# A change to a kernel

A Trainium2 kernel in Tile for eight cores. Each change is traced through the code before it is run; then its result is given, and at the end why.

## The reference

~~~python
import jax, jax.numpy as jnp
from jax import lax
import numpy as np
D_MODEL = 1024
BATCH = 1
SEQ = 1024
DEPTH = 1
CHUNK = 64
LEFT_CHUNKS = 8
BAND = (LEFT_CHUNKS + 1) * CHUNK
ATT_HEADS = 8
ATT_HEAD_DIM = 64
ATT_WIDTH = ATT_HEADS * ATT_HEAD_DIM
MAX_REL = 128
LRU_WIDTH = D_MODEL
LRU_BLOCKS = 16
LRU_BLOCK = LRU_WIDTH // LRU_BLOCKS
CONV_WIDTH = 4
LRU_C = 8.0
D_FF = 2816
N_SUB = 3
EPS = 1e-6
PROJ_SIZES = (ATT_WIDTH, ATT_WIDTH, ATT_WIDTH, LRU_WIDTH, LRU_WIDTH, D_MODEL, D_MODEL)
PROJ_WIDTH = sum(PROJ_SIZES)
kernel_name = "hybrid_chunked_attn_rglru_macaron_block"
def rmsnorm(x, g):
    xf = x.astype(jnp.float32)
    y = xf * lax.rsqrt(jnp.mean(xf * xf, axis=-1, keepdims=True) + EPS)
    return (y * g.astype(jnp.float32)).astype(x.dtype)
def modulate(h, shift, scale):
    return h * (1 + scale[:, None, :]) + shift[:, None, :]
def swiglu(h, w_gu, w_down):
    g, u = jnp.split(h @ w_gu, 2, axis=-1)
    return (jax.nn.silu(g) * u) @ w_down
def chunked_attention(q, k, v, rel_bias):
    b, s, _ = q.shape
    nc = s // CHUNK
    q = q.reshape(b, nc, CHUNK, ATT_HEADS, ATT_HEAD_DIM)
    k = k.reshape(b, nc, CHUNK, ATT_HEADS, ATT_HEAD_DIM)
    v = v.reshape(b, nc, CHUNK, ATT_HEADS, ATT_HEAD_DIM)
    pad = ((0, 0), (LEFT_CHUNKS, 0), (0, 0), (0, 0), (0, 0))
    kp, vp = jnp.pad(k, pad), jnp.pad(v, pad)
    kb = jnp.concatenate([kp[:, j:j + nc] for j in range(LEFT_CHUNKS + 1)], axis=2)
    vb = jnp.concatenate([vp[:, j:j + nc] for j in range(LEFT_CHUNKS + 1)], axis=2)
    scores = jnp.einsum('bnqhd,bnkhd->bhnqk', q, kb).astype(jnp.float32) * (ATT_HEAD_DIM ** -0.5)
    qi = jnp.arange(CHUNK)[:, None]
    kj = jnp.arange(BAND)[None, :]
    rel = jnp.clip(qi - kj + LEFT_CHUNKS * CHUNK, -MAX_REL, MAX_REL) + MAX_REL
    bias = rel_bias.astype(jnp.float32)[:, rel]
    scores = scores + bias[None, :, None, :, :]
    valid = (jnp.arange(nc)[:, None] - LEFT_CHUNKS + jnp.arange(BAND)[None, :] // CHUNK) >= 0
    scores = jnp.where(valid[None, None, :, None, :], scores, jnp.finfo(jnp.float32).min)
    p = jax.nn.softmax(scores, axis=-1).astype(v.dtype)
    out = jnp.einsum('bhnqk,bnkhd->bnqhd', p, vb)
    return out.reshape(b, s, ATT_WIDTH)
def causal_depthwise_conv(x, w, bias):
    rhs = w[:, None, :]
    y = lax.conv_general_dilated(x, rhs, window_strides=(1,), padding=[(CONV_WIDTH - 1, 0)],
                                 dimension_numbers=('NWC', 'WIO', 'NWC'),
                                 feature_group_count=x.shape[-1])
    return y + bias
def block_diag_linear(x, w, bias):
    b, s, _ = x.shape
    xb = x.reshape(b, s, LRU_BLOCKS, LRU_BLOCK)
    return jnp.einsum('bsnk,nkj->bsnj', xb, w).reshape(b, s, LRU_WIDTH) + bias
def rg_lru(x, w_a, b_a, w_x, b_x, lam):
    r = jax.nn.sigmoid(block_diag_linear(x, w_a, b_a).astype(jnp.float32))
    i = jax.nn.sigmoid(block_diag_linear(x, w_x, b_x).astype(jnp.float32))
    log_a = -LRU_C * r * jax.nn.softplus(-lam.astype(jnp.float32))
    a = jnp.exp(log_a)
    mult = jnp.sqrt(-jnp.expm1(2.0 * log_a))
    u = mult * (i * x.astype(jnp.float32))
    def combine(left, right):
        a1, b1 = left
        a2, b2 = right
        return a1 * a2, a2 * b1 + b2
    _, h = lax.associative_scan(combine, (a, u), axis=1)
    return h.astype(x.dtype)
def mixer(h, w_in, rel_bias, conv_w, conv_b, lru_wa, lru_ba, lru_wx, lru_bx, lru_lambda,
          w_att_o, w_rec_o, w_out):
    proj = h @ w_in
    idx = [int(v) for v in np.cumsum(PROJ_SIZES)[:-1]]
    q, k, v, xr, yr, g_att, g_rec = jnp.split(proj, idx, axis=-1)
    att = chunked_attention(q, k, v, rel_bias) @ w_att_o
    xr = causal_depthwise_conv(xr, conv_w, conv_b)
    rec = (rg_lru(xr, lru_wa, lru_ba, lru_wx, lru_bx, lru_lambda) * jax.nn.gelu(yr)) @ w_rec_o
    merged = jax.nn.sigmoid(g_att) * att + jax.nn.sigmoid(g_rec) * rec
    return merged @ w_out
def sandwich(x, fn, g_pre, g_post, shift, scale, gate, res_w):
    h = modulate(rmsnorm(x, g_pre), shift, scale)
    y = rmsnorm(fn(h), g_post)
    return x + res_w * gate[:, None, :] * y
def setup_float32(seed: int = 0) -> dict:
    key = jax.random.key(0)
    ks = jax.random.split(key, 24)
    L, D, F, W = DEPTH, D_MODEL, D_FF, LRU_WIDTH
    nrm = lambda k, shape, fan_in: jax.random.normal(k, shape, jnp.float32) * (fan_in ** -0.5)
    u = jax.random.uniform(ks[20], (L, W), jnp.float32, 0.9, 0.999)
    p = u ** (1.0 / LRU_C)
    lam = jnp.log(p) - jnp.log1p(-p)
    return {
        "x": jax.random.normal(ks[0], (BATCH, SEQ, D), jnp.float32),
        "c": jax.random.normal(ks[1], (BATCH, D), jnp.float32),
        "w_ada": nrm(ks[2], (L, D, N_SUB * 3 * D), D) * 0.5,
        "b_ada": 0.02 * jax.random.normal(ks[3], (L, N_SUB * 3 * D), jnp.float32),
        "norm_pre": 1.0 + 0.05 * jax.random.normal(ks[4], (L, N_SUB, D), jnp.float32),
        "norm_post": 1.0 + 0.05 * jax.random.normal(ks[5], (L, N_SUB, D), jnp.float32),
        "ffn1_w_gu": nrm(ks[6], (L, D, 2 * F), D),
        "ffn1_w_down": nrm(ks[7], (L, F, D), F),
        "w_in": nrm(ks[8], (L, D, PROJ_WIDTH), D),
        "rel_bias": 0.5 * jax.random.normal(ks[9], (L, ATT_HEADS, 2 * MAX_REL + 1), jnp.float32),
        "conv_w": nrm(ks[10], (L, CONV_WIDTH, W), CONV_WIDTH),
        "conv_b": 0.02 * jax.random.normal(ks[11], (L, W), jnp.float32),
        "lru_wa": nrm(ks[12], (L, LRU_BLOCKS, LRU_BLOCK, LRU_BLOCK), LRU_BLOCK),
        "lru_ba": 0.02 * jax.random.normal(ks[13], (L, W), jnp.float32),
        "lru_wx": nrm(ks[14], (L, LRU_BLOCKS, LRU_BLOCK, LRU_BLOCK), LRU_BLOCK),
        "lru_bx": 0.02 * jax.random.normal(ks[15], (L, W), jnp.float32),
        "lru_lambda": lam,
        "w_att_o": nrm(ks[16], (L, ATT_WIDTH, D), ATT_WIDTH),
        "w_rec_o": nrm(ks[17], (L, W, D), W),
        "w_out": nrm(ks[18], (L, D, D), D),
        "ffn2_w_gu": nrm(ks[19], (L, D, 2 * F), D),
        "ffn2_w_down": nrm(ks[21], (L, F, D), F),
    }
def reference_float32(x, c, w_ada, b_ada, norm_pre, norm_post, ffn1_w_gu, ffn1_w_down, w_in, rel_bias,
              conv_w, conv_b, lru_wa, lru_ba, lru_wx, lru_bx, lru_lambda, w_att_o, w_rec_o,
              w_out, ffn2_w_gu, ffn2_w_down):
    b = x.shape[0]
    c_act = jax.nn.silu(c)
    for l in range(DEPTH):
        mod = (c_act @ w_ada[l] + b_ada[l]).reshape(b, N_SUB, 3, D_MODEL)
        ffn1 = lambda h: swiglu(h, ffn1_w_gu[l], ffn1_w_down[l])
        mix = lambda h: mixer(h, w_in[l], rel_bias[l], conv_w[l], conv_b[l], lru_wa[l], lru_ba[l],
                              lru_wx[l], lru_bx[l], lru_lambda[l], w_att_o[l], w_rec_o[l], w_out[l])
        ffn2 = lambda h: swiglu(h, ffn2_w_gu[l], ffn2_w_down[l])
        x = sandwich(x, ffn1, norm_pre[l, 0], norm_post[l, 0], mod[:, 0, 0], mod[:, 0, 1], mod[:, 0, 2], 0.5)
        x = sandwich(x, mix, norm_pre[l, 1], norm_post[l, 1], mod[:, 1, 0], mod[:, 1, 1], mod[:, 1, 2], 1.0)
        x = sandwich(x, ffn2, norm_pre[l, 2], norm_post[l, 2], mod[:, 2, 0], mod[:, 2, 1], mod[:, 2, 2], 0.5)
    return x
_drawn_inputs = setup_float32
def setup_float32(seed=0):
    import zlib
    import numpy as np
    out = dict(_drawn_inputs(seed))
    spreads = {}
    factors = {'norm_post': 3.156, 'rel_bias': 3.193, 'conv_b': 3.043, 'lru_ba': 26.935, 'lru_bx': 8.0}
    for name, (base, spread) in spreads.items():
        noise = np.random.default_rng([zlib.crc32(name.encode()), seed]).standard_normal(out[name].shape)
        drawn = base * np.exp(spread * noise) if base else spread * noise
        out[name] = __import__('jax').numpy.asarray(drawn.astype(out[name].dtype))
    for name, factor in factors.items():
        out[name] = (out[name] * factor).astype(out[name].dtype)
    return out
def setup_inputs():
    return {k: jnp.asarray(v).astype(jnp.bfloat16) for k, v in setup_float32(0).items()}
def reference(**inputs):
    out = reference_float32(**{k: v.astype(jnp.float32) for k, v in inputs.items()})
    return jax.tree.map(lambda v: v.astype(jnp.bfloat16), out)
~~~

## The kernel

This version passes the check below. Parts that the changes do not touch are left out, as marked.

~~~python
import concourse.bass as bass
from concourse import mybir
BF = mybir.dt.bfloat16
F32 = mybir.dt.float32
ACTF = mybir.ActivationFunctionType
ALU = mybir.AluOpType
AX = mybir.AxisListType
EIGHT = ("core_a", "core_b", "hbm")
D = 1024
DFF = 2816
FL = DFF // 8
EPS = 1e-6
# ... lines 13 to 24 left out
        "lru_bx": (None, EIGHT),
        "lru_lambda": (None, EIGHT),
    }
def kernel(tc, ins, outs):
    nc = tc.nc
    out = outs[0]
    GROUP = [list(range(8))]
    pid = nc.sync.partition_id()
    from contextlib import ExitStack
    with ExitStack() as es:
        P = lambda name, bufs=1, **k: es.enter_context(tc.sbuf_pool(name=name, bufs=bufs, **k))
        dst = P("dst")
        cst = P("cst")
        wts = P("wts")
        reg = P("reg")
        work = P("work", 2)
        psum = es.enter_context(tc.psum_pool(name="mm", bufs=4))
        psum2 = es.enter_context(tc.psum_pool(name="mm2", bufs=2))
        es.enter_context(tc.manual_schedule(engines={mybir.EngineType.PE}))
        hta = dst.tile([128, 8, 8, 128], BF, name="hta")
        htb = dst.tile([128, 8, 8, 128], BF, name="htb")
        ract = dst.tile([128, 22, 128], BF, name="ract")
        rrec = dst.tile([128, 8, 128], BF, name="rrec")
        rg = dst.tile([128, 8, 256], BF, name="rg")
        ratt = dst.tile([128, 4, 128], BF, name="ratt")
        rmod0 = dst.tile([128, 8, 16], F32, name="rmod0")
        rmod1 = dst.tile([128, 8, 56], F32, name="rmod1")
        def after(dma, *insts):
# ... lines 53 to 58 stand in the diff
        nc.scalar.dma_start(out=ccol[:], in_=ins["c"][0].rearrange("(p o) -> p o", o=1))
        rb = cst.tile([1, 257], BF, name="rb")
        rflip = cst.tile([128, 2], BF, name="rflip")
        ada = wts.tile([128, 9216], BF, name="ada", tag="A")
        nc.sync.dma_start(out=ada[:, 0:2048], in_=ins["w_ada"][0][:, 0:2048])
        vrow = cst.tile([128, 128], BF, name="vrow")
        nc.scalar.dma_start(out=vrow[0:72, :], in_=ins["b_ada"][0].rearrange("(j p) -> j p", p=128))
        nc.scalar.dma_start(out=vrow[72:96, :], in_=ins["norm_pre"][0].rearrange("s (j p) -> (s j) p", p=128))
        def load_gu(name):
            g = wts.tile([128, 8, FL], BF, name=name + "g", tag="wg")
# ... lines 69 to 83 stand in the diff
        winb = wts.tile([128, 8, 320], BF, name="winb")
        win = ins["w_in"][0]
        def load_win(dst_ap, base, n):
            d = nc.sync.dma_start(out=dst_ap, in_=win[:, bass.ds(pid * n + base, n)].rearrange("(k p) f -> p k f", p=128))
            after(d, lastac)
        def load_mixer():
            load_win(wina[:, :, 128:256], 1536, 128)
            load_win(wina[:, :, 0:64], 0, 64)
            load_win(wina[:, :, 64:128], 512, 64)
            load_win(wina[:, :, 256:384], 2560, 128)
            load_win(winb[:, :, 0:64], 1024, 64)
            load_win(winb[:, :, 64:192], 3584, 128)
            load_win(winb[:, :, 192:320], 4608, 128)
        ident = cst.tile([128, 128], BF, name="ident")
        anti = cst.tile([128, 128], BF, name="anti")
        halfi = cst.tile([128, 128], BF, name="halfi")
        ones = cst.tile([128, 128], BF, name="ones")
        nhalf = cst.tile([128, 1], F32, name="nhalf")
        warm = cst.tile([128, 1], F32, name="warm")
        nc.vector.memset(nhalf[:], -0.5)
        nc.scalar.activation(out=warm[:], in_=nhalf[:], func=ACTF.Silu)
        nc.vector.memset(ident[:], 0.0)
        nc.vector.memset(ones[:], 1.0)
        nc.vector.memset(anti[:], 0.0)
        nc.vector.memset(halfi[:], 0.0)
        for t, v, pat, base in ((ident, 1.0, -1, 0), (anti, 1.0, 1, -127), (halfi, 0.5, -1, 0)):
            nc.gpsimd.affine_select(out=t[:], in_=t[:], compare_op=ALU.not_equal, fill=v, base=base,
                                    pattern=[[pat, 128]], channel_multiplier=1)
# ... lines 112 to 114 left out
        def load_small():
            nc.sync.dma_start(out=rflip[:], in_=ins["rel_bias"][0, 0, 0:256].rearrange("(a p) -> p a", p=128))
            nc.sync.dma_start(out=rb[:], in_=ins["rel_bias"][0])
            nc.sync.dma_start(out=vrow2[0:4, :], in_=ins["conv_w"][0])
            for i, n in enumerate(["conv_b", "lru_ba", "lru_bx", "lru_lambda"]):
                nc.sync.dma_start(out=vrow2[4 + i:5 + i, :], in_=ins[n][:, :])
            nc.gpsimd.memset(wab[:], 0.0)
            nc.gpsimd.memset(wxb[:], 0.0)
            for b in range(2):
                s = slice(64 * b, 64 * b + 64)
                nc.sync.dma_start(out=wab[s, s], in_=ins["lru_wa"][0, b])
                nc.sync.dma_start(out=wxb[s, s], in_=ins["lru_wx"][0, b])
        def position_bias():
# ... lines 128 to 135 left out
            hankel = bass.AP(tensor=rdram, offset=0, ap=[[1, 128], [1, 640]])
            nc.sync.dma_start(out=bh[:], in_=hankel)
        es.enter_context(tc.collective(
            replica_groups=GROUP,
            shared_outs=[hta[:], htb[:], ract[:], rrec[:], rg[:], ratt[:], rmod0[:], rmod1[:]],
# ... lines 141 to 144 left out
        def send(dst_ap, src_ap, acq, **kw):
            s = next(semi)
            inc = cc.remote_dma_broadcast_einops(dst_ap, src_ap, remote_sem=s, **kw)
            cc.wait_inc(s, inc, acquire=[acq])
        def rsqrt(ms):
            r = work.tile([128, 1], F32, name="rstd")
            nc.gpsimd.tensor_tensor(out=r[:], in0=ms, in1=nhalf[:], op=ALU.pow)
            return r
        PIECES = (0, 1, 2, 3)
        def keep_warm(n):
            pw = psum2.tile([128, 512], F32, name="pw", tag="ps")
            for i in range(n):
                nc.tensor.matmul(pw[:], lhsT=ident[:], rhs=xb0[:, 0:512], start=True, stop=True)
        def transposes(srcs, scl, shf, hsrc, ht):
            last = []
            for n, j in enumerate(PIECES):
                pt = psum.tile([128, 2, 128], F32, name="ptn", tag="mm")
                for k in range(2):
                    kk = 2 * j + k
                    for i, (xs, dg) in enumerate(srcs):
                        nc.tensor.matmul(pt[:, k, :], lhsT=xs[:, kk * 128:(kk + 1) * 128], rhs=dg[:], start=(i == 0), stop=(i == len(srcs) - 1))
                if scl is None:
                    eng = nc.scalar.copy if n % 2 else nc.vector.tensor_copy
                    last.append(eng(out=hsrc[:, 2 * j:2 * j + 2, :], in_=pt[:]))
                else:
                    for k in range(2):
# ... lines 171 to 173 left out
                        if n % 2:
                            last.append(nc.scalar.activation(out=o, in_=pt[:, k, :], func=ACTF.Identity, scale=sc, bias=sf))
                        else:
                            last.append(nc.vector.tensor_scalar(out=o, in0=pt[:, k, :], scalar1=sc, scalar2=sf, op0=ALU.mult, op1=ALU.add))
                dv = ht[:, :, 2 * j:2 * j + 2, :]
                send(dv.rearrange("p r k t -> p r (k t)"), hsrc[:, 2 * j:2 * j + 2, :].rearrange("p k t -> p (k t)"), dv,
                     repeat="R p f -> S p R f")
            return last
        cact = cst.tile([128, 1], BF, name="cact")
        nc.scalar.activation(out=cact[:], in_=ccol[:], func=ACTF.Silu)
        hs0 = work.tile([128, 8, 128], BF, name="hs", tag="hs", bufs=1)
        junk = work.tile([128, 1024], BF, name="junk", tag="junk", bufs=1)
        ss0 = cst.tile([128, 1], F32, name="ss0")
        nc.scalar.activation(out=junk[:], in_=xb0[:], func=ACTF.Square, accum_out=ss0[:])
        sxx = cst.tile([128, 1], F32, name="sxx0")
        nc.vector.tensor_scalar(out=sxx[:], in0=ss0[:], scalar1=1.0 / D, scalar2=EPS, op0=ALU.mult, op1=ALU.add)
        r0 = rsqrt(sxx[:])
        dg0 = work.tile([128, 128], BF, name="dgn")
        nc.vector.tensor_scalar_mul(out=dg0[:], in0=ident[:], scalar1=r0[:])
        def ada_piece(j0, j1, rm):
            n = j1 - j0
            pm = psum.tile([128, n], F32, name="pm", tag="mm")
            for j in range(n):
                nc.tensor.matmul(pm[:, j:j + 1], lhsT=ada[:, (j0 + j) * 128:(j0 + j + 1) * 128], rhs=cact[:], start=True, stop=True)
            sm = cst.tile([128, n], F32, name=f"sm{j0}")
            cp = nc.vector.tensor_copy(out=sm[:], in_=pm[:])
            send(rm[:], sm[:], rm[:], repeat="R p f -> S p R f")
# ... lines 201 to 206 stand in the diff
        def bulk1():
            d = nc.sync.dma_start(out=ada[:, 2048:9216], in_=ins["w_ada"][0][:, 2048:9216])
            after(d, *arrived)
            load_small()
            return load_down("ffn1_w_down", *arrived)
        wreco = wts.tile([128, 8, 1024], BF, name="wreco")
        watto = wts.tile([128, 4, 1024], BF, name="watto")
        pvec = psum.tile([128, 128], F32, name="pvec", tag="mm")
        nc.tensor.matmul(pvec[:, 0:120], lhsT=vrow[0:120, :], rhs=ident[0:120, 0:120], start=True, stop=True)
        vec = cst.tile([128, 128], F32, name="vec")
        nc.vector.tensor_copy(out=vec[:, 0:120], in_=pvec[:, 0:120])
        def mod_finish(j0, j1, rm):
            nc.vector.tensor_reduce(out=mod[:, j0:j1], in_=rm[:].rearrange("p r j -> p j r"), axis=AX.X, op=ALU.add)
            nc.vector.tensor_add(out=mod[:, j0:j1], in0=mod[:, j0:j1], in1=vec[:, j0:j1])
        scl = [scl0] + [cst.tile([128, 8], F32, name=f"scl{s}") for s in (1, 2)]
        gcol = [cst.tile([128, 8], F32, name=f"gcol{s}") for s in range(3)]
        grow = [cst.tile([128, 1024], BF, name=f"grow{s}") for s in range(3)]
        shf = [mod[:, 24 * s:24 * s + 8] for s in range(3)]
        def mk_scl(s):
            nc.vector.scalar_tensor_tensor(out=scl[s][:], in0=mod[:, 24 * s + 8:24 * s + 16], scalar=1.0,
                                           in1=vec[:, 72 + 8 * s:80 + 8 * s], op0=ALU.add, op1=ALU.mult)
        def mk_gate(s):
            nc.vector.scalar_tensor_tensor(out=gcol[s][:], in0=mod[:, 24 * s + 16:24 * s + 24], scalar=(0.5, 1.0, 0.5)[s],
                                           in1=vec[:, 96 + 8 * s:104 + 8 * s], op0=ALU.mult, op1=ALU.mult)
            dgg = work.tile([128, 8, 128], BF, name="dgg", tag="junk", bufs=1)
            nc.vector.tensor_tensor(out=dgg[:], in0=ident[:].unsqueeze(1).to_broadcast([128, 8, 128]),
                                    in1=gcol[s][:].unsqueeze(2).to_broadcast([128, 8, 128]), op=ALU.mult)
            pb = psum2.tile([128, 1024], F32, name="pb", tag="ps")
            for h in range(2):
                nc.tensor.matmul(pb[:, h * 512:(h + 1) * 512], lhsT=ones[:], rhs=dgg[:, 4 * h:4 * h + 4, :], start=True, stop=True)
            nc.scalar.copy(out=grow[s][:], in_=pb[:])
        mod_finish(0, 16, rmod0)
        mk_scl(0)
        for k in range(8):
                v = hta[:, :, k, :]
                i = nc.vector.tensor_scalar(out=v, in0=v, scalar1=scl[0][:, k:k + 1], scalar2=shf[0][:, k:k + 1], op0=ALU.mult, op1=ALU.add)
                if k == 0:
                    arrived.append(i)
        wd1 = bulk1()
        dcw = cst.tile([128, 4, 128], BF, name="dcw")
        hba = cst.tile([128, 2], F32, name="hba")
        sp = cst.tile([128, 1], F32, name="sp")
        ch = cst.tile([128, 1], F32, name="ch")
        nch = cst.tile([128, 1], F32, name="nch")
        def lru_vectors():
            pvec = psum.tile([128, 128], F32, name="pvec", tag="mm")
            nc.tensor.matmul(pvec[:, 0:8], lhsT=vrow2[:], rhs=ident[0:8, 0:8], start=True, stop=True)
            nc.vector.tensor_copy(out=vec[:, 120:128], in_=pvec[:, 0:8])
            for j in range(4):
                nc.vector.tensor_scalar_mul(out=dcw[:, j, :], in0=ident[:], scalar1=vec[:, 120 + j:121 + j])
            nc.vector.tensor_scalar_mul(out=hba[:], in0=vec[:, 125:127], scalar1=0.5)
            nc.scalar.activation(out=sp[:], in_=vec[:, 127:128], func=ACTF.Softplus, scale=-1.0)
# ... lines 259 to 265 stand in the diff
                m = (t1 - t0) * 16
# ... lines 267 to 277 stand in the diff
                    nc.scalar.activation(out=sg[0:m, :], in_=pg[h][0:m, :], func=ACTF.Silu)
                    la = nc.vector.tensor_tensor(out=ac[0:m, h * 512:(h + 1) * 512], in0=pu[0:m, h, :], in1=sg[0:m, :], op=ALU.mult)
                dv = ract[:, t0:t1, :]
                send(dv, ac[0:m].rearrange("p (s f) -> p s f", s=8), dv, rearrange="R (t q) S f -> S (R q) t f", sizes=dict(q=16))
            return la
        def ffn_down(wd, hook=None):
            py = [psum.tile([128, 512], F32, name="py", tag="mm") for _ in range(2)]
            for i, (t0, t1, h) in enumerate(((0, 8, 0), (8, 16, 0), (0, 16, 1), (16, 22, 0), (16, 22, 1))):
                for t in range(t0, t1):
                    nc.tensor.matmul(py[h][:], lhsT=ract[:, t, :], rhs=wd[:, t, h * 512:(h + 1) * 512], start=(t == 0), stop=(t == 21))
                if hook is not None:
                    hook(i)
            return py
        def norm_chain(py, s, x_f, x_b, sxx, xname, final=False):
            ssy = work.tile([128, 2], F32, name="ssy", bufs=1)
            syy = work.tile([128, 2], F32, name="syy", bufs=1)
            sxy = work.tile([128, 2], F32, name="sxy", bufs=1)
            yg = work.tile([128, 1024], BF, name="yg", bufs=1)
            sy0 = work.tile([128, 1], F32, name="sy0", bufs=1)
            hcs = [slice(h * 512, (h + 1) * 512) for h in range(2)]
            def sq_y(h):
                junk = work.tile([128, 512], BF, name="junka", tag="junka")
                nc.scalar.activation(out=junk[:], in_=py[h][:], func=ACTF.Square, accum_out=ssy[:, h:h + 1])
            def gated(h):
                return nc.vector.tensor_tensor(out=yg[:, hcs[h]], in0=py[h][:], in1=grow[s][:, hcs[h]], op=ALU.mult)
            def cross(h):
                junk = work.tile([128, 512], BF, name="junkv", tag="junkv")
                nc.vector.scalar_tensor_tensor(out=junk[:], in0=yg[:, hcs[h]], scalar=2.0 / D, in1=x_b[:, hcs[h]],
                                               op0=ALU.mult, op1=ALU.mult, accum_out=sxy[:, h:h + 1])
            def sq_yg(h):
                junk = work.tile([128, 512], BF, name="junka", tag="junka")
                nc.scalar.activation(out=junk[:], in_=yg[:, hcs[h]], func=ACTF.Square, accum_out=syy[:, h:h + 1])
# ... lines 310 to 315 left out
                for h in range(2):
                    cross(h)
                    sq_yg(h)
            ms = work.tile([128, 1], F32, name="ms")
            nc.vector.tensor_scalar(out=ms[:], in0=ssy[:, 1:2], scalar1=sy0[:], scalar2=1.0 / D, op0=ALU.add, op1=ALU.mult)
            r = rsqrt(ms[:])
            if final:
                x3 = work.tile([128, 1024], BF, name=xname, tag="junk", bufs=1)
                for h in range(2):
                    hc = slice(h * 512, (h + 1) * 512)
                    nc.vector.scalar_tensor_tensor(out=x3[:, hc], in0=yg[:, hc], scalar=r[:], in1=x_f[:, hc], op0=ALU.mult, op1=ALU.add)
                return x3
            s2 = work.tile([128, 2], F32, name="s2", bufs=1)
            nc.vector.tensor_scalar(out=s2[:, 0:1], in0=syy[:, 0:1], scalar1=syy[:, 1:2], scalar2=1.0 / D, op0=ALU.add, op1=ALU.mult)
            nc.vector.tensor_add(out=s2[:, 1:2], in0=sxy[:, 0:1], in1=sxy[:, 1:2])
            t1 = work.tile([128, 1], F32, name="t1", bufs=1)
            nc.vector.tensor_scalar(out=t1[:], in0=s2[:, 0:1], scalar1=r[:], scalar2=s2[:, 1:2], op0=ALU.mult, op1=ALU.add)
            sxn = cst.tile([128, 1], F32, name="sx" + xname)
            nc.vector.tensor_scalar(out=sxn[:], in0=t1[:], scalar1=r[:], scalar2=sxx[:], op0=ALU.mult, op1=ALU.add)
            r2 = rsqrt(sxn[:])
            dga = work.tile([128, 128], BF, name="dgna")
            dgb = work.tile([128, 128], BF, name="dgnb")
            nc.vector.tensor_scalar(out=dga[:], in0=ident[:], scalar1=r[:], scalar2=r2[:], op0=ALU.mult, op1=ALU.mult)
            nc.vector.tensor_scalar_mul(out=dgb[:], in0=ident[:], scalar1=r2[:])
            return yg, r, [(yg, dga), (x_b, dgb)], sxn
        def mod_rest():
            ada_piece(16, 72, rmod1)
# ... lines 343 to 351 stand in the diff
        mk_scl(1)
        mk_scl(2)
        py1 = ffn_down(wd1, gates)
        wout = wts.tile([128, 8, 1024], BF, name="wout", tag="A")
        yg1, rr1, srcs, sxx1 = norm_chain(py1, 0, xb0, xb0, sxx, "x1")
        keep_warm(14)
        hs1 = work.tile([128, 8, 128], BF, name="hs", tag="hs", bufs=1)
        last1 = transposes(srcs, scl[1], shf[1], hs1, htb)
        x1 = cst.tile([128, 1024], F32, name="x1")
        after(nc.scalar.activation(out=warm[:], in_=nhalf[:], func=ACTF.Gelu_apprx_tanh), *last1)
        i = nc.vector.scalar_tensor_tensor(out=x1[:], in0=yg1[:], scalar=rr1[:], in1=xb0[:], op0=ALU.mult, op1=ALU.add)
# ... lines 363 to 369 stand in the diff
            after(i, *last1)
        for r, c in ((slice(64, 128), slice(576, 640)), (slice(0, 64), slice(0, 64))):
            after(nc.vector.memset(bh[r, c], NEG), *last1)
        off = [0]
        def rt(shape, dt, name, nbuf=1):
            sz = 1
            for v in shape[1:]:
                sz *= v
            sz *= 4 if dt == F32 else 2
            sz = -(-sz // 32) * 32
            t = [reg.tile(shape, dt, name=f"{name}{i}", offset=off[0] + i * sz) for i in range(nbuf)]
            off[0] += sz * nbuf
            assert off[0] <= 22 * 2048, off[0]
            return t[0] if nbuf == 1 else t
        xrp = rt([128, 1028], BF, "xrp")
# ... lines 385 to 391 stand in the diff
        gy = rt([128, 1024], BF, "gy")
        rec = rt([128, 1024], BF, "rec")
        qk = rt([128, 1024], BF, "qk")
        kp = rt([128, 1024], BF, "kp")
        vv = rt([128, 8, 128], BF, "vv")
        gs = rt([128, 8, 256], BF, "gs")
        ats = rt([64, 8, 128], BF, "ats")
        pe = rt([128, 640], BF, "pe", 2)
        pT = rt([128, 5, 128], BF, "pT", 2)
        after(nc.vector.memset(xrp[:, 0:4], 0.0), *last1)
        after(nc.vector.memset(kp[64:128, :], 0.0), *last1)
        after(nc.vector.memset(vv[:, :, 64:128], 0.0), *last1)
        keep_warm(8)
        pxr = [psum.tile([128, 512], F32, name="pxr", tag="mm") for _ in range(2)]
        pqk = [psum.tile([128, 512], F32, name="pqk", tag="mm") for _ in range(2)]
        pyr = psum2.tile([128, 2, 512], F32, name="pyr", tag="ps")
        for k in range(8):
# ... lines 409 to 417 stand in the diff
            nc.vector.tensor_copy(out=kp[0:64, hs], in_=pqk[h][64:128, :])
        nc.scalar.activation(out=gy[:], in_=pyr[:].rearrange("p h f -> p (h f)"), func=ACTF.Gelu_apprx_tanh)
        def vproj(R):
            pv = psum.tile([128, 320], F32, name="pv", tag="mm")
# ... lines 422 to 428 stand in the diff
            nk = nb * 128
            j0 = (b0 - (R - 4)) * 128
            ps = psum2.tile([128, 640], F32, name="ps", tag="ps")
            for a, b in ((0, min(nk, 512)), (512, nk)):
                if b <= a:
                    continue
                nc.tensor.matmul(ps[:, a:b], lhsT=qk[:, R * 128:(R + 1) * 128], rhs=kp[:, b0 * 128 + a:b0 * 128 + b], start=True, stop=False)
                nc.tensor.matmul(ps[:, a:b], lhsT=anti[:], rhs=bh[:, j0 + a:j0 + b], start=False, stop=True)
# ... lines 437 to 448 stand in the diff
                if b <= a:
                    continue
                ptp = psum.tile([128, 4, 128], F32, name="ptp", tag="mm")
                for kb in range(a, b):
                    nc.tensor.matmul(ptp[:, kb - a, :], lhsT=pe[R % 2][:, kb * 128:(kb + 1) * 128], rhs=dg[:], start=True, stop=True)
                if a == 0:
                    nc.scalar.copy(out=pT[R % 2][:, a:b, :], in_=ptp[:, 0:b - a, :])
                else:
                    nc.vector.tensor_copy(out=pT[R % 2][:, a:b, :], in_=ptp[:, 0:b - a, :])
        def pvmul(R):
            b0, nb = span(R)
            po = psum.tile([128, 128], F32, name="po", tag="mm")
            for kb in range(nb):
                nc.tensor.matmul(po[:], lhsT=vv[:, b0 + kb, :], rhs=pT[R % 2][:, kb, :], start=(kb == 0), stop=(kb == nb - 1))
            nc.vector.tensor_copy(out=ats[:, R, :], in_=po[0:64, :])
        vproj(0)
        for h in range(2):
            pc = psum.tile([128, 512], F32, name="pc", tag="mm")
# ... lines 467 to 501 stand in the diff
        send(ratt[:], ats[:], ratt[:], rearrange="R (t q) S f -> S (R q) t f", sizes=dict(q=16))
        nc.scalar.activation(out=warm[:], in_=su7[:], func=ACTF.Silu)
        prec = psum2.tile([128, 2, 512], F32, name="prec", tag="ps")
        m12 = [work.tile([128, 1024], BF, name=f"m{i}", bufs=1) for i in range(2)]
        for h in range(2):
            for k in range(8):
                nc.tensor.matmul(prec[:, h, :], lhsT=rrec[:, k, :], rhs=wreco[:, k, h * 512:(h + 1) * 512], start=(k == 0), stop=(k == 7))
        g4 = lambda ap: ap.rearrange("p (r f) -> p r f", r=4)
        for h in range(2):
            nc.vector.scalar_tensor_tensor(out=g4(m12[0][:, h * 512:(h + 1) * 512]), in0=rg[:, 4 * h:4 * h + 4, 128:256], scalar=1.0,
                                           in1=g4(prec[:, h, :]), op0=ALU.add, op1=ALU.mult)
        mgT = work.tile([128, 8, 128], BF, name="mgT", bufs=1)
        for h in range(2):
            pa = psum.tile([128, 512], F32, name="pa", tag="mm")
            for t in range(4):
                nc.tensor.matmul(pa[:], lhsT=ratt[:, t, :], rhs=watto[:, t, h * 512:(h + 1) * 512], start=(t == 0), stop=(t == 3))
            nc.vector.scalar_tensor_tensor(out=g4(m12[1][:, h * 512:(h + 1) * 512]), in0=rg[:, 4 * h:4 * h + 4, 0:128], scalar=1.0,
                                           in1=g4(pa[:]), op0=ALU.add, op1=ALU.mult)
        for h in range(2):
            pt = psum.tile([128, 4, 128], F32, name="ptm", tag="mm")
            for k in range(4):
                kk = 4 * h + k
                for i in range(2):
                    nc.tensor.matmul(pt[:, k, :], lhsT=m12[i][:, kk * 128:(kk + 1) * 128], rhs=halfi[:], start=(i == 0), stop=(i == 1))
            nc.vector.tensor_copy(out=mgT[:, 4 * h:4 * h + 2, :], in_=pt[:, 0:2, :])
            nc.scalar.copy(out=mgT[:, 4 * h + 2:4 * h + 4, :], in_=pt[:, 2:4, :])
        py2 = [psum.tile([128, 512], F32, name="py2", tag="mm") for _ in range(2)]
        for k0, h in ((0, 0), (0, 1), (4, 0), (4, 1)):
            for k in range(k0, k0 + 4):
                nc.tensor.matmul(py2[h][:], lhsT=mgT[:, k, :], rhs=wout[:, k, h * 512:(h + 1) * 512], start=(k == 0), stop=(k == 7))
        yg2, rr2, srcs, sxx2 = norm_chain(py2, 1, x1, x1b, sxx1, "x2")
        keep_warm(14)
        hs2 = work.tile([128, 8, 128], BF, name="hs", tag="hs", bufs=1)
        last2 = transposes(srcs, scl[2], shf[2], hs2, hta)
        x2 = cst.tile([128, 1024], F32, name="x2")
# ... lines 537 to 543 stand in the diff
        for h in range(2):
            o3 = htb[:, 4 * h:4 * h + 4].rearrange("p r k t -> p (r k t)").rearrange("p (r f) -> p r f", r=8)
            send(o3, x3[:, h * 512:(h + 1) * 512], o3, repeat="R p f -> S p R f")
            nc.sync.dma_start(out=ov[:, :, h * 512:(h + 1) * 512], in_=o3)
~~~

## The check

Each version is built for the chip and then run in the instruction-level simulator with its race detector on. The run must end, and the outputs must be finite and agree with the reference within bounds. A version can fail by a data race, a semaphore race, a deadlock, NaN or inf, wrong values, a read of memory that it has not written, or a refusal by the build. The simulator fills memory that was never written with NaN and refuses most reads of bytes that still belong to an earlier tile. Tile gives a tile its slot at its first write; tiles of one tag take their slots in the order in which the code first writes them, while other ready work may be reordered; a deadlock over slots is found when the kernel is built. The race detector takes semaphore waits and drains, with what follows from them, as order. Queue order serves between TensorE's matmuls and transposes, except in the row-tile case below; on another engine it does not order a compute instruction's write after an earlier compute instruction's read, whatever the distance. It also counts as data races, when nothing orders them, two engines on one PSUM bank and 32-partition quadrant, reads included; two matmuls from different row tiles of one tiling mode into one bank and quadrant; and two Pool instructions in which different Q7 cores both read or both write the same 16 partitions, the cores being counted from each operand's start partition. A wait on an engine's compute instruction covers its earlier compute instructions. Most reads of SBUF or PSUM bytes last written under another tensor's name are refused, padding included.

## Change 1, to the kernel above

~~~diff
--- before.py
+++ after.py
@@ -53,6 +53,10 @@
             for i in insts:
                 tc.add_manual_dep(dma.ins, i.ins.name, mybir.DependencyInfo(mybir.DependencyClass.Sync, mybir.DependencyReason.DATA),
                                   reason="load behind the exchange")
+        def behind(inst, prev):
+            tc.add_manual_dep(inst.ins, prev.ins.name, mybir.DependencyInfo(mybir.DependencyClass.NoSync, mybir.DependencyReason.DATA),
+                              reason="issue order")
+            return inst
         xb0 = cst.tile([128, 1024], BF, name="xb0")
         nc.sync.dma_start(out=xb0[:], in_=ins["x"][0])
         ccol = cst.tile([128, 1], BF, name="ccol")
@@ -69,15 +73,15 @@
             u = wts.tile([128, 8, FL], BF, name=name + "u", tag="wu")
             src = ins[name][0]
             d = nc.sync.dma_start(out=g[:], in_=src[:, bass.ds(pid * FL, FL)].rearrange("(k p) f -> p k f", p=128))
-            d2 = nc.sync.dma_start(out=u[:], in_=src[:, bass.ds(pid * FL + DFF, FL)].rearrange("(k p) f -> p k f", p=128))
-            return g, u, (d, d2)
+            second = lambda: nc.sync.dma_start(out=u[:], in_=src[:, bass.ds(pid * FL + DFF, FL)].rearrange("(k p) f -> p k f", p=128))
+            return g, u, d, second
         def load_down(name, *behind):
             t = reg.tile([128, 22, 1024], BF, name=name, offset=0)
             src = ins[name][0].rearrange("(R t q) d -> t R q d", t=22, q=16)
             for a in range(22):
                 after(nc.sync.dma_start(out=t[:, a, :], in_=src[a]), *behind)
             return t
-        wg1, wu1, _ = load_gu("ffn1_w_gu")
+        wg1, wu1, _, load_u1 = load_gu("ffn1_w_gu")
         nc.scalar.dma_start(out=vrow[96:120, :], in_=ins["norm_post"][0].rearrange("s (j p) -> (s j) p", p=128))
         vrow2 = cst.tile([8, 128], BF, name="vrow2")
         wina = wts.tile([128, 8, 384], BF, name="wina")
@@ -201,6 +205,7 @@
             return cp
         smc = ada_piece(0, 16, rmod0)
         last0 = transposes([(xb0, dg0)], None, None, hs0, hta)
+        after(load_u1(), *last0)
         mod = cst.tile([128, 72], F32, name="mod")
         scl0 = cst.tile([128, 8], F32, name="scl0")
         arrived = []
@@ -259,7 +264,7 @@
             nc.vector.tensor_scalar_mul(out=ch[:], in0=sp[:], scalar1=-4.0)
             nc.vector.tensor_scalar_mul(out=nch[:], in0=sp[:], scalar1=4.0)
         TS = ((0, 8), (8, 16), (16, 22))
-        def ffn_up(ht, wg, wu, hook=None):
+        def ffn_up(ht, wg, wu, hook=None, g_first=False):
             for i, (t0, t1) in enumerate(TS):
                 if i == 2 and hook is not None:
                     hook()
@@ -267,11 +272,16 @@
                 cs = slice(t0 * 16, t1 * 16)
                 pg = [psum.tile([128, 512], F32, name="pg", tag="mm") for _ in range(2)]
                 pu = psum2.tile([128, 2, 512], F32, name="pu", tag="ps")
-                for k in range(8):
-                    for h in range(2):
-                        nc.tensor.matmul(pg[h][0:m, :], lhsT=wg[:, k, cs], rhs=ht[:, 4 * h:4 * h + 4, k, :], start=(k == 0), stop=(k == 7))
-                    for h in range(2):
-                        nc.tensor.matmul(pu[0:m, h, :], lhsT=wu[:, k, cs], rhs=ht[:, 4 * h:4 * h + 4, k, :], start=(k == 0), stop=(k == 7))
+                gm = lambda k: [nc.tensor.matmul(pg[h][0:m, :], lhsT=wg[:, k, cs], rhs=ht[:, 4 * h:4 * h + 4, k, :], start=(k == 0), stop=(k == 7)) for h in range(2)]
+                um = lambda k: [nc.tensor.matmul(pu[0:m, h, :], lhsT=wu[:, k, cs], rhs=ht[:, 4 * h:4 * h + 4, k, :], start=(k == 0), stop=(k == 7)) for h in range(2)]
+                if i == 0 and g_first:
+                    for f in (gm, um):
+                        for k in range(8):
+                            f(k)
+                else:
+                    for k in range(8):
+                        gm(k)
+                        um(k)
                 ac = work.tile([128, 1024], BF, name="ac")
                 for h in range(2):
                     sg = work.tile([128, 512], BF, name="sg")
@@ -343,9 +353,9 @@
             lru_vectors()
             position_bias()
         def gates(i):
-            if i < 3:
-                mk_gate(i)
-        lastac = ffn_up(hta, wg1, wu1, mod_rest)
+            if i in (1, 2):
+                mk_gate(i - 1)
+        lastac = ffn_up(hta, wg1, wu1, mod_rest, g_first=True)
         load_mixer()
         after(nc.sync.dma_start(out=watto[:], in_=ins["w_att_o"][0].rearrange("(p t) d -> p t d", t=4)), lastac)
         mod_finish(16, 72, rmod1)
@@ -363,7 +373,8 @@
         after(i, *last1)
         x1b = work.tile([128, 1024], BF, name="xbf", bufs=1)
         nc.vector.tensor_copy(out=x1b[:], in_=x1[:])
-        wg2, wu2, d = load_gu("ffn2_w_gu")
+        wg2, wu2, d, load_u2 = load_gu("ffn2_w_gu")
+        d = (d, load_u2())
         d = (nc.sync.dma_start(out=wreco[:], in_=ins["w_rec_o"][0].rearrange("(k p) d -> p k d", p=128)),) + d + (
             nc.sync.dma_start(out=wout[:], in_=ins["w_out"][0].rearrange("(k p) d -> p k d", p=128)),)
         for i in d:
@@ -385,7 +396,6 @@
         xc = rt([128, 1024], BF, "xc")
         tr = rt([128, 1024], F32, "tr")
         aa = rt([128, 1024], F32, "aa")
-        th = rt([128, 1024], BF, "th")
         ti = rt([128, 1024], BF, "ti")
         sq = rt([128, 1024], BF, "sq")
         bb = rt([128, 1024], BF, "bb")
@@ -409,9 +419,8 @@
             for lo, pp in ((128, (pxr[0][:], pxr[1][:])), (0, (pqk[0][:], pqk[1][:])), (256, (pyr[:, 0, :], pyr[:, 1, :]))):
                 for h in range(2):
                     nc.tensor.matmul(pp[h], lhsT=wina[:, k, lo:lo + 128], rhs=htb[:, 4 * h:4 * h + 4, k, :], start=(k == 0), stop=(k == 7))
-        for h in range(2):
-            hs = slice(h * 512, (h + 1) * 512)
-            nc.vector.tensor_copy(out=xrp[:, 4 + h * 512:516 + h * 512], in_=pxr[h][:])
+        nc.vector.tensor_copy(out=xrp[:, 4:516], in_=pxr[0][:])
+        nc.scalar.copy(out=xrp[:, 516:1028], in_=pxr[1][:])
         for h in range(2):
             hs = slice(h * 512, (h + 1) * 512)
             nc.scalar.activation(out=qk[:, hs], in_=pqk[h][:], func=ACTF.Copy, scale=0.125)
@@ -422,7 +431,7 @@
             for k in range(8):
                 nc.tensor.matmul(pv[:], lhsT=htb[:, R, k, :], rhs=winb[:, k, :], start=(k == 0), stop=(k == 7))
             nc.vector.tensor_copy(out=vv[:, R, 0:64], in_=pv[:, 0:64].rearrange("p (q t) -> p t q", t=4))
-            nc.scalar.activation(out=gs[:, R, :], in_=pv[:, 64:320], func=ACTF.Tanh, scale=0.5)
+            return nc.scalar.activation(out=gs[:, R, :], in_=pv[:, 64:320], func=ACTF.Tanh, scale=0.5)
         span = lambda R: (max(0, R - 4), R + 1 - max(0, R - 4))
         def scores(R):
             b0, nb = span(R)
@@ -437,12 +446,12 @@
             nm = work.tile([128, 1], F32, name="nm")
             nc.vector.reduce_max(out=nm[:], in_=ps[:, 0:nk], axis=AX.X, negate=True)
             su = work.tile([128, 1], F32, name="su")
-            nc.scalar.activation(out=pe[R % 2][:, 0:nk], in_=ps[:, 0:nk], func=ACTF.Exp, bias=nm[:], accum_out=su[:])
+            ex = nc.scalar.activation(out=pe[R % 2][:, 0:nk], in_=ps[:, 0:nk], func=ACTF.Exp, bias=nm[:], accum_out=su[:])
             ri = work.tile([128, 1], F32, name="ri")
             nc.vector.reciprocal(out=ri[:], in_=su[:])
             dg = work.tile([128, 128], BF, name="dga")
             nc.vector.tensor_scalar_mul(out=dg[:], in0=ident[:], scalar1=ri[:])
-            return dg, su
+            return dg, su, ex
         def ptrans(R, dg):
             b0, nb = span(R)
             for a, b in ((0, min(nb, 4)), (4, nb)):
@@ -467,35 +476,48 @@
             for j in range(4):
                 nc.tensor.matmul(pc[:], lhsT=dcw[:, j, :], rhs=xrp[:, h * 512 + 1 + j:h * 512 + 513 + j], start=(j == 0), stop=(j == 3))
             nc.vector.tensor_scalar_add(out=xc[:, h * 512:(h + 1) * 512], in0=pc[:], scalar1=vec[:, 124:125])
-        vproj(1)
+        dgs = {}
+        dgs[0], _, ex0 = scores(0)
+        t1 = vproj(1)
+        last = []
         for h in range(2):
             hs = slice(h * 512, (h + 1) * 512)
             for w, o, b in ((wab, tr, 0), (wxb, ti, 1)):
                 pr = psum.tile([128, 512], F32, name="pr", tag="mm")
                 nc.tensor.matmul(pr[:], lhsT=w[:], rhs=xc[:, hs], start=True, stop=True)
-                nc.scalar.activation(out=o[:, hs], in_=pr[:], func=ACTF.Tanh, scale=0.5, bias=hba[:, b:b + 1])
-        dgs = {0: scores(0)[0]}
-        nc.scalar.activation(out=th[:], in_=tr[:], func=ACTF.Tanh, scale=nch[:], bias=nch[:])
-        nc.scalar.activation(out=aa[:], in_=tr[:], func=ACTF.Exp, scale=ch[:], bias=ch[:])
-        nc.vector.scalar_tensor_tensor(out=xc[:], in0=ti[:], scalar=1.0, in1=xc[:], op0=ALU.add, op1=ALU.mult)
-        nc.gpsimd.tensor_tensor(out=tr[:], in0=aa[:], in1=aa[:], op=ALU.mult)
-        nc.vector.scalar_tensor_tensor(out=tr[:], in0=tr[:], scalar=1.0, in1=th[:], op0=ALU.add, op1=ALU.mult)
-        nc.scalar.activation(out=sq[:], in_=tr[:], func=ACTF.Sqrt, scale=0.25)
-        nc.gpsimd.tensor_tensor(out=bb[:], in0=sq[:], in1=xc[:], op=ALU.mult)
+                behind(nc.scalar.activation(out=o[:, hs], in_=pr[:], func=ACTF.Tanh, scale=0.5, bias=hba[:, b:b + 1]), t1)
+        dgs[1], _, ex1 = scores(1)
         for h in range(2):
             hs = slice(h * 512, (h + 1) * 512)
-            nc.vector.tensor_tensor_scan(out=tr[:, hs], data0=aa[:, hs], data1=bb[:, hs], initial=tr[:, 511:512] if h else 0.0, op0=ALU.mult, op1=ALU.add)
-            nc.gpsimd.tensor_tensor(out=rec[:, hs], in0=tr[:, hs], in1=gy[:, hs], op=ALU.mult)
-        send(rrec[:], rec[:].rearrange("p (s f) -> p s f", s=8), rrec[:], rearrange="R p S f -> S p R f")
-        prec = None
+            nc.scalar.activation(out=aa[:, hs], in_=tr[:, hs], func=ACTF.Tanh, scale=nch[:], bias=nch[:])
+        root = nc.scalar.activation(out=sq[:], in_=aa[:], func=ACTF.Sqrt)
+        pre = nc.scalar.activation(out=warm[:], in_=nhalf[:], func=ACTF.Exp)
+        for i in (pre, ex0, ex1):
+            behind(i, root)
+        for R in (2, 3, 4):
+            behind(vproj(R), pre)
+        for h in range(2):
+            hs = slice(h * 512, (h + 1) * 512)
+            nc.vector.scalar_tensor_tensor(out=xc[:, hs], in0=ti[:, hs], scalar=1.0, in1=xc[:, hs], op0=ALU.add, op1=ALU.mult)
+            nc.vector.tensor_scalar_add(out=tr[:, hs], in0=aa[:, hs], scalar1=1.0)
+            nc.vector.reciprocal(out=tr[:, hs], in_=tr[:, hs])
+            nc.vector.tensor_scalar(out=aa[:, hs], in0=tr[:, hs], scalar1=2.0, scalar2=-1.0, op0=ALU.mult, op1=ALU.add)
+            nc.gpsimd.tensor_tensor(out=xc[:, hs], in0=xc[:, hs], in1=sq[:, hs], op=ALU.mult)
+            nc.gpsimd.tensor_tensor(out=bb[:, hs], in0=tr[:, hs], in1=xc[:, hs], op=ALU.mult)
         for R in range(8):
-            if R + 1 < 8:
-                dgs[R + 1], su7 = scores(R + 1)
+            ptrans(R, dgs[R])
             if R + 2 < 8:
-                vproj(R + 2)
-                if R + 2 == 7:
-                    send(rg[:], gs[:], rg[:], rearrange="R p S f -> S p R f")
-            ptrans(R, dgs[R])
+                dgs[R + 2], su7, _ = scores(R + 2)
+            if R < 2:
+                hs = slice(R * 512, (R + 1) * 512)
+                nc.vector.tensor_tensor_scan(out=tr[:, hs], data0=aa[:, hs], data1=bb[:, hs], initial=tr[:, 511:512] if R else 0.0, op0=ALU.mult, op1=ALU.add)
+                nc.gpsimd.tensor_tensor(out=rec[:, hs], in0=tr[:, hs], in1=gy[:, hs], op=ALU.mult)
+            if R == 2:
+                send(rrec[:], rec[:].rearrange("p (s f) -> p s f", s=8), rrec[:], rearrange="R p S f -> S p R f")
+            if R + 5 < 8:
+                vproj(R + 5)
+            if R == 3:
+                send(rg[:], gs[:], rg[:], rearrange="R p S f -> S p R f")
             if R >= 1:
                 pvmul(R - 1)
         pvmul(7)
@@ -537,7 +559,7 @@
         after(nc.vector.scalar_tensor_tensor(out=x2[:], in0=yg2[:], scalar=rr2[:], in1=x1[:], op0=ALU.mult, op1=ALU.add), *last2)
         wd2 = load_down("ffn2_w_down", *last2)
         keep_warm(7)
-        ffn_up(hta, wg2, wu2)
+        ffn_up(hta, wg2, wu2, lambda: mk_gate(2))
         py3 = ffn_down(wd2)
         x3 = norm_chain(py3, 2, x2, None, None, "x3", final=True)
         ov = out[0].rearrange("(r p) d -> p r d", p=128)
~~~

### Trace

1. Hunks in order.
 - `behind` adds a NoSync edge, which is scheduling order only.
 - `load_gu` returns one DMA and a `second` callable. The ffn1 half `wu1` is now loaded by `after(load_u1(), *last0)`.
 - `ffn_up` gains `g_first`: in the first trip all `gm` matmuls come before all `um` matmuls. It touches tags "mm" and "ps".
 - `gates` fires at i = 1, 2, and `mk_gate(2)` moves into the second `ffn_up` as its hook.
 - ffn2 loads: the tuple `d` is rebuilt.
 - `th` leaves the `reg` pool.
 - `xrp` is evacuated half by DVE and half by ACT.
 - `vproj` and `scores` return an instruction.
 - The RG-LRU gate math is rewritten over `aa`, `tr`, `sq`, `xc`, `bb`. The attention loop is pipelined two ahead, and the scans and sends move inside it.

2. `load_u1`: who writes `wu1` before `um(0)`? The DMA from `second` fills `u[:]` whole, [128, 8, 352], and is traced before `ffn_up(hta, wg1, wu1, ...)`. Its wait targets `last0`, the four evacuations of `transposes`, none of which needs `wu1`. No cycle, no unwritten read. For ffn2, `d = (d, load_u2())` is a pair, and `(wreco,) + d + (wout,)` is a flat tuple of four DMAs, so the following `for i in d` still works. Tag "wu" passes from `wu1` to `wu2` after the first FFN's last matmul.

3. `g_first`: pg[0] and pg[1] are separate "mm" tiles of one bank each, and `pu` covers two banks. Each group runs k = 0 (`start`) to k = 7 (`stop`). In trip 0 the order is 16 gm then 16 um; in trips 1 and 2 it is alternating as before. The groups share no bank, so no `start` clears another group's bits. Closed by the tile shapes.

4. Gates: `ffn_down(wd1, gates)` has i = 0..4, so i = 1 makes `grow[0]` and i = 2 makes `grow[1]`. `norm_chain(py1, 0, ...)` reads `grow[0]` afterwards, and `norm_chain(py2, 1, ...)` reads `grow[1]`. `grow[2]` is made at i = 2 of the second `ffn_up`, before `norm_chain(py3, 2, ...)`. There `pb` takes a "ps" slot after two `pu` tiles; the first `pu` is released by its `tensor_tensor` reads, traced earlier. `dgg` shares tag "junk" with `x3`, which comes later. Closed.

5. `xrp`: DVE writes columns 4..515 and ACT 516..1027. The source banks are different tiles, pxr[0] and pxr[1]. Columns 0..3 come from the memset. The conv at h = 0, j = 3 reads 4..515, and at h = 1, j = 3 reads 516..1027, all written. ACT may read PSUM and write bf16 to SBUF.

6. Can the `behind` edges deadlock with the PE's fixed order? `ex0` and `ex1` wait for `root`, holding both "ps" slots. `root` reads `aa`, which reads `tr`, filled from the four `pr` matmuls. On the PE those stand after `vproj(1)` and before `scores(1)`. `scores(1)` takes the slot freed by `pyr` or `pw`, whose users are the `gy` activation and the warm matmuls, neither behind `root`. The third "ps" tile is first written by `scores(2)`, after `ptrans(0)`. The `pr` tanhs wait for `t1`, which reads the earlier `pv`. `vproj(2..4)` hold three "mm" slots until `pre` has been issued, and `pre` needs only `root`. No path leads from `root` back to `ex0`. These edges point from an earlier traced instruction to a later one. Scheduling happens on leaving the context, so an acyclic graph should be schedulable.

7. Loop slots. At R = 0: `ptrans(0, dgs[0])`, then `scores(2)` rewrites pe[0] and takes the first "dga" slot, both just used by `ptrans(0)`; next the scan of half 0 and `vproj(5)`. At R = 1: `ptrans(1)`, `scores(3)`, scan of half 1, `vproj(6)`, `pvmul(0)`. At R = 2: `ptrans(2)` rewrites pT[0] after `pvmul(0)` read it; `rrec` is sent with both `rec` halves written; `vproj(7)` fills gs[7]. At R = 3: `rg` is sent with gs 0..7 complete. At R = 5: `scores(7)` sets `su7`. At R = 7: `ptrans(7)`, `pvmul(6)`, then `pvmul(7)` after the loop. The send order rrec, rg, ratt is kept, so `semi` is consumed in the same order and number.

8. In-place buffers: `root` reads all of `aa` before the DVE overwrites `aa[:, hs]`; that is ACT against DVE, and Tile tracks the tile access. Each half of `tr` is overwritten by `tensor_scalar_add` only after its own tanh reads it. The Pool multiply into `bb` reads `tr` before the scan rewrites it, again a tracked dependency. Pool operands are all SBUF, with every operand on the same 128 partitions. Is Sqrt fed a negative? `tr` >= -1 gives nch*tr + nch >= 0, hence tanh >= 0. Each buffer is written before it is read.

9. Does the new algebra give the reference decay? The reference has log_a = -8 · r · softplus(-lam). The code has sp = Softplus(-lam) and `tr` = tanh(z/2), so r = (1 + tr)/2 and L = -log_a = 4·sp·(1 + tr). The old code matched: `ch` = -4·sp and `aa` = exp(ch·tr + ch) = exp(-L) = a.

10. New lines: `aa = Tanh(scale=nch, bias=nch)` gives t = tanh(nch·(1 + tr)). Then `tr = 1/(1 + t)` and `aa = 2·tr - 1` = (1 - t)/(1 + t). For t = tanh(y) that is exp(-2y). To be a = exp(-L), y must be L/2 = 2·sp·(1 + tr), so `nch` must be 2·sp. The diff leaves, as context, `nc.vector.tensor_scalar_mul(out=nch[:], in0=sp[:], scalar1=4.0)`. So y = L, and the scan's decay is exp(-2L) = a².

11. Does another factor cancel it? `hba` is 0.5 times the bias and the tanh scale is 0.5, which only forms tanh(z/2). The wab weights are loaded unscaled. The input term is bb = (1 + ti)·x·sqrt(t)/(1 + t). With 1 + ti = 2i it equals i·x·2·sqrt(t)/(1 + t) = i·x·sqrt(1 - e^(-4L)), that is sqrt(1 - a⁴) instead of sqrt(1 - a²). The error is consistent in both terms, as if LRU_C were 16. Nothing cancels it.

12. Size: setup makes softplus(-lam) = -ln(u)/8 with u in 0.9..0.999, so a = u^r. For u = 0.95, r = 0.5: a = 0.975 but the kernel uses 0.95, and the input factor goes from 0.22 to 0.31. For white input the two recurrences correlate by sqrt((1-a²)(1-a⁴))/(1-a³), about 0.94, a relative error of about one third in `rec`. `rec` enters `merged` through `m12[0]`, and the mixer output is normalised and scaled by norm_post of about 3.16. The error therefore reaches the output at far more than bf16 rounding. All values stay finite: 0 <= a² <= 1.

13. Weighing. The slot, order and ownership checks closed; the least sure is the scheduler's handling of the edges to later traced instructions in step 6. The certain fault is the unchanged `scalar1=4.0` for `nch`, which doubles the decay exponent on every schedule. The forecast is a run that ends with finite outputs that disagree with the reference.

Verdict before the run: it gives wrong values (chance of passing: 4 in 100).

### Result

The version gave wrong values.

~~~text
AssertionError: relative error 1.297074e-01 > 2e-2
assert 0.1297074132931786 < 0.02
~~~

## Trying a fix

Step 10 found it: the kept `scalar1=4.0` for `nch` doubles the exponent under the new tanh form, so the scan decays by a². That is the likely source of the relative error 1.297074e-01 against the bound 2e-2. The repair must supply 2·sp.

~~~diff
--- before.py
+++ after.py
@@ -263,5 +263,5 @@
             nc.scalar.activation(out=sp[:], in_=vec[:, 127:128], func=ACTF.Softplus, scale=-1.0)
             nc.vector.tensor_scalar_mul(out=ch[:], in0=sp[:], scalar1=-4.0)
-            nc.vector.tensor_scalar_mul(out=nch[:], in0=sp[:], scalar1=4.0)
+            nc.vector.tensor_scalar_mul(out=nch[:], in0=sp[:], scalar1=2.0)
         TS = ((0, 8), (8, 16), (16, 22))
         def ffn_up(ht, wg, wu, hook=None, g_first=False):
~~~

With `nch` at 2·sp, t is tanh(L/2), so `aa` becomes exp(-L) and the input factor 2·sqrt(t)/(1 + t) becomes sqrt(1 - a²), as in the reference. No other printed line reads `nch`. Slots, counts and order are unchanged, and the failing run already finished. The remaining risk is a smaller numerical fault hidden beneath this one, such as the bf16 roundings of `sq`, `xc` and `bb`, which look well inside 2e-2. Chance of passing: 95 in 100.

The patched version passed the check.

The patched version passed the check, which confirms that the constant 2.0 for `nch` brings the output within the bound. It was not run on a chip. The patch cures the fault: both the decay and the input factor follow from that one scale. It adds no order and gives up no overlap and no part of the change. No other printed line needs mending.

## Why change 1 failed

The rule comes from the reference's `log_a` and the tanh identity: (1 - tanh(y))/(1 + tanh(y)) is exp(-2y), so a scale feeding the tanh must carry half the exponent. Before the change, `aa` came directly from `Exp` with `ch`, and `nch` fed only `th` = tanh(L), for which 4·sp was right: (a² + 1)·tanh(L) is exactly 1 - a². A chip would compute the same wrong recurrence, since the error lies in the program's constants (not run).

The trace in hindsight. The forecast was right. Steps 9 to 11 decided it: they carried `nch` through tanh and the reciprocal and showed that the input factor does not cancel the error. Two details of step 6 are wrong, neither of weight. `tr` is filled from two of the four `pr` matmuls, those with `wab`; the two with `wxb` fill `ti`. Only the edges on `ex0` and `ex1` make an earlier traced instruction wait for a later one; the other `behind` edges run with the trace order. Step 1 says that the sends move inside the loop; only the send of `rrec` does, since that of `rg` already stood there and that of `ratt` stays after it. The sample in step 12 recounts, and its error of about one third is for `rec`, while the measured 0.13 is for the whole output. Step 6 leaned on a guess about the builder, "should be schedulable". The patched version passes with the same `behind` edges, slots and sends, which settles that doubt and those of steps 2 to 8 for the check.

To carry over. When a change rebuilds an exponential from a tanh identity but keeps a precomputed scale, substitute that scale into the new formula and compare the exponent with the reference, even where the scale's own line is only context in the diff.
